# A change to a kernel

A Trainium2 kernel in raw Bass. Each change is traced through the code before it is run; then its result is given, and at the end why.

## The inputs

From the reference program:

~~~python
D_MODEL = 1024
BATCH = 1
SEQ = 1024
DEPTH = 1
DEC_BATCH = 8
DEC_SEQ = 1
PAST_LEN = 8192
PAGE_SIZE = 128
D_MIX = D_MODEL
C_A = D_MIX // 2
C_B = D_MIX - C_A
HEAD_A = 64
H_A = C_A // HEAD_A
LORA_DECAY = 32
LORA_AAA = 32
LORA_GATE = 96
N_SHIFT = 3 * C_A + LORA_DECAY + LORA_AAA + LORA_GATE
N_IN = N_SHIFT + 2 * C_B
SPLIT_A = (C_A, 2 * C_A, 3 * C_A, 3 * C_A + LORA_DECAY, 3 * C_A + LORA_DECAY + LORA_AAA)
CONV_W = 4
LRU_BLOCKS = 8
LRU_BW = C_B // LRU_BLOCKS
LRU_C = 8.0
N_GROUPS = 4
EXP_PER_GROUP = 4
N_EXPERTS = N_GROUPS * EXP_PER_GROUP
TOP_K = 2
D_EXPERT = 256
ALPHA = (2 * DEPTH) ** 0.25
BETA = (8 * DEPTH) ** -0.25
LN_EPS = 1e-5
GN_EPS = 64e-5
kernel_name = "hymba_rwkv7_rglru_hmoe_deepnorm_step"
~~~

The reference program's inputs, by name, type and shape:

~~~text
x_prompt: float32 [1, 1024, 1024]
x_sample: float32 [8, 1, 1024]
c_prompt: float32 [1, 1024]
c_sample: float32 [8, 1024]
state_wkv: float32 [1, 8, 8, 64, 64]
state_shift: float32 [1, 8, 1024]
state_conv: float32 [1, 8, 3, 512]
state_lru: float32 [1, 8, 512]
w_ada: float32 [1, 1024, 6144]
b_ada: float32 [1, 6144]
w_in: float32 [1, 1024, 2720]
mu_shift: float32 [1, 1696]
w0: float32 [1, 512]
w_decay_up: float32 [1, 32, 512]
a0: float32 [1, 512]
w_a_up: float32 [1, 32, 512]
w_g_up: float32 [1, 96, 512]
k_k: float32 [1, 512]
k_a: float32 [1, 512]
r_k: float32 [1, 8, 64]
lnx_gain: float32 [1, 512]
lnx_bias: float32 [1, 512]
conv_w: float32 [1, 4, 512]
conv_b: float32 [1, 512]
w_rgate: float32 [1, 8, 64, 64]
b_rgate: float32 [1, 512]
w_igate: float32 [1, 8, 64, 64]
b_igate: float32 [1, 512]
lru_lambda: float32 [1, 512]
w_out: float32 [1, 1024, 1024]
ln1_gain: float32 [1, 1024]
ln1_bias: float32 [1, 1024]
w_router_group: float32 [1, 1024, 4]
b_router_group: float32 [1, 4]
w_router_expert: float32 [1, 1024, 16]
b_router_expert: float32 [1, 16]
w_exp_gate: float32 [1, 16, 1024, 256]
w_exp_up: float32 [1, 16, 1024, 256]
w_exp_down: float32 [1, 16, 256, 1024]
ln2_gain: float32 [1, 1024]
ln2_bias: float32 [1, 1024]
~~~

## The kernel

This version passes the check below. Parts that the changes do not touch are left out, as marked.

~~~python
from contextlib import ExitStack
import numpy as np
import concourse.bass as bass
from concourse import mybir
ALU = mybir.AluOpType
ACT = mybir.ActivationFunctionType
F32 = mybir.dt.float32
I32 = mybir.dt.int32
U32 = mybir.dt.uint32
AX_X = mybir.AxisListType.X
P = 128
D_MODEL = 1024
KC = D_MODEL // P
SEQ = 1024
DEC = 8
NTOK = SEQ + DEC
NCOL = NTOK + DEC
NJ = 4
HEAD = 64
CHUNK = 64
HALF = 512
GRP = 256
PAD = 3
# ... lines 24 to 37 left out
class Signal:
    def __init__(self, ctx, nc, name):
        self.sem = ctx.enter_context(nc.semaphore(name))
        self.n = 0
    def on(self, ins, k=1):
        ins.then_inc(self.sem, k)
        self.n += k
# ... lines 45 to 50 stand in the diff
    h2_scr = nc.dram_tensor("h2_scr", (NTOK, D_MODEL), F32, kind="Internal").ap()
    slot_scr = nc.dram_tensor("slot_scr", (STEPS * P, D_MODEL), F32, kind="Internal").ap()
    with ExitStack() as ctx:
        def sb(name, shape, stack=ctx):
            return stack.enter_context(nc.sbuf_tensor(name, shape, F32))
        def sem(name):
            return ctx.enter_context(nc.semaphore(name))
        ps = ctx.enter_context(nc.psum_tensor("ps", [P, 8, 512], F32))
        arena = ctx.enter_context(nc.sbuf_tensor("arena", [P, ARENA], F32))
        at = [0]
        def take(n):
            at[0] += n
            assert at[0] <= ARENA
            return arena[:, at[0] - n:at[0]]
# ... lines 65 to 70 left out
        ident = take(P)
        blk_ones = take(P)
        blk_mean = take(P)
# ... lines 74 to 81 stand in the diff
        iota_t = take(STEPS + 1)
        falling = take(4)
        diff_s = take(DEC)
        tok_id = take(9)
        valid = take(9)
# ... lines 87 to 97 left out
        rs = take(1)
# ... lines 99 to 133 left out
        def names(*ns):
            return {n: sem(n) for n in ns}
        h = names("up_mm", "gate_mm", "k_turns", "bonus_mm", "y_turns",
# ... lines 137 to 147 stand in the diff
        SAMP = {}
        for who, steps in (("pe", ("s_up", "s_norm", "s_gates", "s_bonmm", "s_turn", "s_yturn", "s_mean", "s_var")),
# ... lines 150 to 196 left out
        chain_v = Signal(ctx, nc, "chain_v")
        chain_a = Signal(ctx, nc, "chain_a")
        chain_p = Signal(ctx, nc, "chain_p")
        pk, pr, pv, prec = (take(PAD + NCOL) for _ in range(4))
        pwa = take(PAD + NCOL)[0:64]
        pgd = take(PAD + NCOL)[0:96]
        win = v3(take(3 * KC * P), 3)
# ... lines 204 to 210 left out
        kept, ARs = [], []
        for n in range(2):
            o = (2 + 8 * n) * HALF
            kept.append([work[:, o + i * HALF:o + (i + 1) * HALF] for i in range(8)])
            ARs.append(work[:, o:o + 2 * HALF].rearrange("p (w t) -> p w t", w=2))
        GB = 5888
# ... lines 217 to 227 stand in the diff
                    nonlocal o
                    o += n
# ... lines 230 to 244 stand in the diff
                self.vb = take(512)
                self.vtok = self.vb[:, 0:256].rearrange("p (a t) -> p a t", a=2)
# ... lines 247 to 256 stand in the diff
                [grpb[:, NMOD * i:NMOD * (i + 1)] for i in range(2)])
        brow0 = grpb[:, 9984:9984 + 512]
        mrow0 = grpb[:, 10496:10496 + 512]
# ... lines 260 to 266 left out
        at[0] = base
# ... lines 268 to 307 left out
        at[0] = late
# ... lines 309 to 315 left out
        at[0] = late
# ... lines 317 to 330 left out
        V, A, T, G = nc.vector, nc.scalar, nc.tensor, nc.gpsimd
        HV = {**h, **g_, **samp}
# ... lines 333 to 340 left out
        def _(sp):
# ... lines 342 to 348 left out
            for n in range(3):
                sp.dma_start(win[:, n % 3, :], w_in[n]).then_inc(ld_win[n % 3], 16)
            def load_win(n):
                sp.wait_ge(win_mm, 3 * (n - 3 + 2) + 3)
                sp.dma_start(win[:, n % 3, :], w_in[n]).then_inc(ld_win[n % 3], 16)
# ... lines 354 to 357 left out
            for u in range(2 * KC):
# ... lines 359 to 362 left out
                if u == 10:
# ... lines 364 to 371 stand in the diff
                sp.dma_start(wout[:, k, :], w_out[k]).then_inc(ld_wout, 16)
            sp.wait_ge(HV["half_done"], 2 * NJ)
            sp.wait_ge(HV["y_out"], 4 * NJ)
# ... lines 375 to 418 left out
        def _(pool):
            def link(ins):
                chain_p.on(ins)
                pool.wait_ge(chain_p.sem, chain_p.n)
            def select(t, pattern, op, base, cm):
                link(G.affine_select(out=t, in_=t, compare_op=op, fill=0.0, base=base, pattern=pattern,
                                     channel_multiplier=cm))
            def same_block(t, size):
# ... lines 427 to 435 stand in the diff
                for dst, src in ((rg, w_rg), (ig, w_ig)):
                    r0 = slice(64 * n, 64 * n + 64)
                    pool.dma_start(dst[r0, :, r0], src[:, r0, :].rearrange("j c d -> c j d")).then_inc(ld_samp, 16)
            link(G.memset(ones, 1.0))
            link(G.memset(eps[:, 1:2], GN_EPS))
            G.memset(eps[:, 0:1], LN_EPS).then_inc(consts_ready, 1)
# ... lines 442 to 465 stand in the diff
            link(G.iota(iota_t, [[P, STEPS + 1]], base=0, channel_multiplier=0, allow_small_or_imprecise_dtypes=True))
            link(G.iota(tok_id, [[P, 9]], base=0, channel_multiplier=1, allow_small_or_imprecise_dtypes=True))
            link(G.iota(falling, [[-1, 4]], base=4, channel_multiplier=0, allow_small_or_imprecise_dtypes=True))
            select(valid[:, 8:9], [[1, 1]], ALU.is_ge, DEC - 1, -1)
            select(tok_id[:, 8:9], [[1, 1]], ALU.is_ge, DEC - 1, -1)
            G.tensor_scalar(blk_mean, blk_ones, 1.0 / HEAD, None, ALU.mult).then_inc(consts_ready, 1)
# ... lines 472 to 478 left out
            def mod_rows(r):
                pool.wait_ge(mod_out, r + 1)
                link(G.tensor_tensor(mrow[:, r, :], mrow[:, r, :], brow[:, r, :], ALU.add))
                for c in range(4):
                    n = ((0, 0, 2, 2), (1, 1, 3, 3))[r][c]
                    pool.dma_start(mod_scr[n, :, 512 * (c % 2):512 * (c % 2) + 512],
# ... lines 485 to 492 stand in the diff
            pool.wait_ge(win_mm, 3 * (5 * NJ + 2))
# ... lines 494 to 496 left out
            pool.wait_ge(HV["y_out"], 16)
# ... lines 498 to 503 left out
            for n, q in enumerate((0, 1, 2, 4, 5)):
                src = flat[q].rearrange("(r k) -> r k", k=HEAD).unsqueeze(1).to_broadcast([64, 2, HEAD])
                pool.dma_start(s_row[:, n, :], src).then_inc(HV["s_rows"], 16)
            pool.dma_start(s_vr, flat[3].rearrange("(r k) -> r k", k=32)).then_inc(HV["s_rows"], 16)
            def modulate(i):
                rt = TILES[i][1]
                src = rowb if i < 8 else rows_s
# ... lines 511 to 516 left out
                G.tensor_tensor(n2[0:rt, i % 2, :], n2[0:rt, i % 2, :], src[0:rt, 2, :], ALU.add).then_inc(h2_ready, 1)
# ... lines 518 to 543 left out
            def finish(i):
                rt = TILES[i][1]
                pool.wait_ge(y_normed, i + 1)
                G.tensor_tensor(fz[i][0:rt], fz[i][0:rt], lnr[0:rt, 3, :], ALU.add).then_inc(y_ready, 1)
# ... lines 548 to 559 left out
        def _(pe):
# ... lines 561 to 581 left out
            for m in range(4):
                tr_ = T.transpose(bank[6][:, P * m:P * m + P], mrow0[:, P * m:P * m + P], ident)
            tr_.then_inc(xn_turned, 1)
            pe.wait_ge(consts_ready, 3)
# ... lines 586 to 602 stand in the diff
                            pe.wait_ge(mod_out, 1)
                        pe.wait_ge(ld_ada[u % 2], 16 * (u // 2 + 1))
                        mod_mms(u % KC, ada[u % 2])
                    if beside:
                        beside(c)
# ... lines 608 to 613 left out
            project(0, lambda k: wlo[:, k, 0:64], 64)
            project(1, lambda k: wlo[:, k, 64:160], 96)
            pe.wait_ge(ld_const, 16 * 9)
# ... lines 617 to 626 stand in the diff
                    if c == 0:
# ... lines 628 to 636 left out
                    if c == 1:
                        pe.wait_ge(HV["ta_ready"], 2 * j + 2)
                        pe.wait_ge(HV["sq_ready"], 2 * j + 2)
                        for n in range(8):
# ... lines 641 to 646 stand in the diff
                            for hh in range(2):
                                mm = T.matmul(bank[4 + 2 * (n // 4)][HEAD * hh:HEAD * hh + HEAD, P * (n % 4):P * (n % 4) + P],
# ... lines 649 to 654 stand in the diff
                            pe.wait_ge(HV["gates_tanh"], 2 * j + hf + 1)
                            pe.wait_ge(HV["rkp_ready"], 2 * j + hf + 1)
                            T.matmul(bank[3 + 2 * hf], blk_ones, kept[hf][7], start=True,
# ... lines 658 to 672 stand in the diff
                    it = 2 * j + hf
                    t0 = PAD + hf * HALF
                    AR0, AR1, bb, k2, Bh, Kh, eP, rkp = kept[hf]
                    AR = ARs[hf]
                    def heads():
                        for hh in range(2):
                            for a in range(2):
                                yield hh, a, slice(HEAD * hh, HEAD * hh + HEAD)
                    def stage(g, name, waits, products):
                        gi = 2 * it + g
                        for w in waits:
                            pe.wait_ge(HV[w], gi + 1)
# ... lines 685 to 692 stand in the diff
                        return slice(grp[g].c0 + P * a, grp[g].c0 + P * a + P)
                    def grams(m, n, g, src):
                        q = grp[g]
# ... lines 696 to 698 left out
                        mm.then_inc(HV[("gram_b", "gram_k")[n]], 1)
# ... lines 700 to 703 left out
                    else:
                        pe.wait_ge(HV["y_roots"], 2 * it)
# ... lines 706 to 718 stand in the diff
                        v0 = PAD + m * HALF + q.c0
                        pe.wait_ge(HV["ak_out"], 4 * j + 2 * m + g + 1)
                        for a in range(2):
                            for b_, o, src in ((2, 0, AR0_[:, toks(g, a)]), (2, 256, Kh_[:, toks(g, a)]),
                                               (3, 0, pv[:, v0 + P * a:v0 + P * a + P]),
# ... lines 724 to 778 stand in the diff
                                q.btok[HEAD * c:HEAD * c + HEAD, a, :]) for a in range(2) for c in range(2)])
                    def y_products(g):
                        q = grp[g]
# ... lines 782 to 786 left out
                    def state_step(g, n):
                        q = grp[g]
                        gi = 2 * it + g
                        if n == 0:
                            pe.wait_ge(HV["tt_out"], gi + 1)
                            pe.wait_ge(HV["rh_out"], gi + 1)
# ... lines 793 to 804 left out
                        t_ = slice(P * a + HEAD * c, P * a + HEAD * c + HEAD)
                        T.matmul(q.bank(1)[:, t_], S[:, n % 2, :], q.rh[:, t_], start=False,
                                 stop=(n == 3), skip_group_check=True)
                        T.matmul(out, q.tt[:, c, a, :], S[:, n % 2, :], start=False, stop=True).then_inc(state_mm, 1)
# ... lines 809 to 814 left out
                    pe.wait_ge(HV["y_out"], 2 * it + 1)
# ... lines 816 to 821 left out
                    if hf == 0:
                        grams(1, 1, 0, kept[1][3])
                    state_step(1, 3)
# ... lines 825 to 833 stand in the diff
                        mm = T.matmul(bank[5][:, 2 * n:2 * n + 2], tmp[:, P * n:P * n + P], one_head(blk_mean),
# ... lines 835 to 840 left out
                    pe.wait_ge(HV["y_sums"], 2 * it + 2)
# ... lines 842 to 899 left out
            for i in range(1, 9):
                if i == 4:
                    pe.wait_ge(HV["s_yrow"], 16)
                    T.transpose(bank[7][:, 0:SN], s_yrow, ident[0:SN, 0:SN]).then_inc(SAMP["s_yturn"][0], 1)
# ... lines 904 to 996 left out
        def _(act):
            def link(ins):
                chain_a.on(ins)
                act.wait_ge(chain_a.sem, chain_a.n)
# ... lines 1001 to 1013 left out
            def turned_out(i):
                r0, rt = TILES[i]
                act.wait_ge(xn_turned, i + 1)
                A.activation(hT[:, 4:8, r0:r0 + rt],
                             ps[:, 1 + 2 * (i % 3), :].rearrange("p (k t) -> p k t", k=4)[:, :, 0:rt],
                             ACT.Copy).then_inc(ht_act, 1)
# ... lines 1020 to 1030 left out
            for k in HT_ACT:
                last = A.activation(hT[:, k, 0:SEQ], hT[:, k, 0:SEQ], ACT.Identity, bias=modT[:, k, 0:1],
                                    scale=modT[:, 8 + k, 0:1])
            last.then_inc(ht_act, 1)
            def chunk_out(n, c, dst, gate=None):
                c0, w = COLS[c]
                act.wait_ge(win_mm, 3 * n + c + 1)
                if gate is None:
                    A.activation(dst[:, PAD + c0:PAD + c0 + w], ps[0:dst.shape[0], c, 0:w], ACT.Copy).then_inc(win_out, 1)
# ... lines 1040 to 1044 left out
            def project_out(n, dst, beside=None, gate=None):
                for c in range(3):
                    chunk_out(n, c, dst, gate)
                    u = 3 * n + c
                    if u in (KC - 1, 2 * KC - 1):
                        act.wait_ge(mod_mm, KC + u + 1)
                        A.activation(mrow[:, u // KC, :], ps[:, 7, :], ACT.Copy).then_inc(mod_out, 1)
                    if beside:
                        beside(c)
# ... lines 1054 to 1059 left out
            for j in range(NJ):
                def decays_norms(c):
                    if c == 0:
                        for hf in range(2):
                            sq, lam, cum, eN, aa, kk = prep_bufs[hf]
# ... lines 1065 to 1076 left out
                    if c == 2:
                        for hf in range(2):
                            sq, lam, cum, eN, aa, kk = prep_bufs[hf]
                            act.wait_ge(HV["cum_ready"], 2 * j + hf + 1)
                            A.activation(kept[hf][6], cum, ACT.Exp)
                            A.activation(lam, lam, ACT.Exp)
                            A.activation(eN, cum, ACT.Exp, scale=-1.0).then_inc(HV["exp_ready"], 1)
# ... lines 1084 to 1092 stand in the diff
                    act.wait_ge(HV["gate_mm"], 2 * j + hf + 1)
                    link(A.activation(tr, ps[:, 3 + 2 * hf, :], ACT.Tanh, scale=0.5, bias=dcol(D_RG, j)))
# ... lines 1095 to 1104 left out
                for hf in range(2):
                    it = 2 * j + hf
                    eP = kept[hf][6]
# ... lines 1108 to 1115 stand in the diff
                        A.activation(q.vb, q.bank(3), ACT.Copy)
# ... lines 1117 to 1134 stand in the diff
                        A.activation(Y[:, q.c0:q.c0 + GRP], q.bank(1)[:, 0:GRP], ACT.Copy).then_inc(HV["y_out"], 1)
                        if g == 0 and hf and j < NJ - 1:
                            chunk_out(7 + 5 * j, 0, pk)
                    act.wait_ge(HV["y_sums"], 2 * it + 1)
# ... lines 1139 to 1141 left out
                    act.wait_ge(HV["y_turns"], 3 * it + 2)
# ... lines 1143 to 1145 left out
            def tile_act(dst, src, f, scale, bias):
                for j in range(NJ):
                    s_ = dcol(scale, j) if isinstance(scale, int) else scale
                    last = A.activation(dst[:, j, :], src(j), f, scale=s_, bias=dcol(bias, j))
# ... lines 1150 to 1155 left out
            A.activation(s_g, ps[:, 6, 0:SN].rearrange("p (j b) -> p j b", j=NJ), ACT.Copy).then_inc(SAMP["s_wa"][0], 1)
# ... lines 1157 to 1168 left out
            def h2t_copy(i):
# ... lines 1170 to 1173 left out
                for n in range(2):
                    last = A.activation(h2t[:, 4 * n:4 * n + 4, 0:rt],
                                        ps[:, 4 + n, :].rearrange("p (k t) -> p k t", k=4)[:, :, 0:rt], ACT.Copy)
                last.then_inc(h2t_out, 1)
# ... lines 1178 to 1197 left out
            def rows_copy(s, b):
                act.wait_ge(xg_turned, s + 1)
                A.activation(xgt[b].rearrange("p k t -> p (k t)"), ps[:, 0:2, :].rearrange("p b x -> p (b x)"),
                             ACT.Copy).then_inc(xgt_out, 1)
# ... lines 1202 to 1232 left out
            for i, (r0, rt) in enumerate(TILES):
                for a in range(2):
                    last = A.activation(wdiag[i][:, P * a:P * a + P], ident, ACT.Identity, scale=rt_s[5 + a][:, i:i + 1])
# ... lines 1236 to 1243 left out
        def _(dve):
            def link(ins):
                chain_v.on(ins)
                dve.wait_ge(chain_v.sem, chain_v.n)
            def lag(ins):
                chain_v.on(ins)
                dve.wait_ge(chain_v.sem, chain_v.n - 1)
# ... lines 1251 to 1255 left out
            TT, TS, STT = V.tensor_tensor, V.tensor_scalar, V.scalar_tensor_tensor
# ... lines 1257 to 1314 left out
            V.memset(rs, 0.0).then_inc(lora_shifted, 1)
            dve.wait_ge(lora_tanh, 2)
            done(TS(pgd[:, PAD:S1], pgd[:, PAD:S1], 0.5, 0.5, ALU.mult, ALU.add), lora_ready, 1)
            for j in range(NJ):
                def shift_tile(q, b_, mu):
# ... lines 1320 to 1323 left out
                    for o, n, before_, d_ in parts:
                        dst = psm[:, q, j, :] if n == DEC else b_[:, o:o + n]
                        last = STT(out=dst, in0=d_, scalar=pcol(mu, j), in1=b_[:, o:o + n], op0=ALU.mult, op1=ALU.add)
# ... lines 1327 to 1338 left out
                for n1, cols, sq, lam, cum, eN, aa, kk, AR0, AR1, bb, k2, Bh, Kh, eP, rkp in halves:
                    dve.wait_ge(HV["ta_ready"], n1)
# ... lines 1341 to 1358 left out
                for n1, cols, sq, lam, cum, eN, aa, kk, AR0, AR1, bb, k2, Bh, Kh, eP, rkp in halves:
                    lag(TT(bb, kk, aa, ALU.mult))
                for n1, cols, sq, lam, cum, eN, aa, kk, AR0, AR1, bb, k2, Bh, Kh, eP, rkp in halves:
# ... lines 1362 to 1368 stand in the diff
                link(shift_tile(1, pr, MU_R))
                for n1, cols, sq, lam, cum, eN, aa, kk, AR0, AR1, bb, k2, Bh, Kh, eP, rkp in halves:
# ... lines 1371 to 1405 left out
                for n in range(2):
                    o = PAD + n * HALF
                    dve.wait_ge(HV["bonus_mm"], 2 * j + n + 1)
                    TT(kept[n][7], ps[:, 3 + 2 * n, :], pv[:, o:o + HALF], ALU.mult).then_inc(HV["bonus_out"], 1)
# ... lines 1410 to 1418 left out
                for n, (xc, tr, ti, t2, hs) in enumerate(lru_bufs):
                    y_ = yT[:, NJ + j, HALF * n:HALF * n + HALF]
                    last = TT(y_, hs, y_, ALU.mult)
                done(last, HV["prep_done"], j + 1)
                for hf in range(2):
                    it = 2 * j + hf
                    n1 = it + 1
# ... lines 1426 to 1435 stand in the diff
                        TT(q.dtg.rearrange("p h a w t -> p (h a) (w t)"),
                           banks2(gi % 2, 0, 512).rearrange("p b (a x) -> p (b a) x", a=2),
                           mask_dt.rearrange("p w t -> p (w t)").unsqueeze(1).to_broadcast([P, 4, 256]),
                           ALU.mult).then_inc(HV["dt_out"], 1)
                    def strict_k(gi):
                        q = grp[gi % 2]
                        dve.wait_ge(HV["gram_k"], gi + 1)
                        TT(q.ak.rearrange("p h a w t -> p (h a) (w t)"),
# ... lines 1444 to 1452 stand in the diff
                        strict_k(2 * it)
                    else:
# ... lines 1455 to 1481 stand in the diff
                        dve.wait_ge(HV["rt_mm"], gi)
                        TT(q.rh, AR1[:, q.c0:q.c0 + GRP], q.bank(0)[:, 0:GRP], ALU.add).then_inc(HV["rh_out"], 1)
                        link(TT(q.tt, banks2(g, 2, 256).rearrange("p c (a t) -> p c a t", a=2),
                                blk_ones.unsqueeze(1).unsqueeze(1).to_broadcast([P, 2, 2, P]), ALU.mult))
                        for n in range(4):
                            t_ = q.tt[:, n % 2, n // 2, :]
                            end = q.c0 + CHUNK * n + CHUNK - 1
                            last = STT(out=t_, in0=ident, scalar=eP[:, end:end + 1], in1=t_, op0=ALU.mult, op1=ALU.add)
                        last.then_inc(HV["tt_out"], 1)
                    def next_state(g, n):
                        dve.wait_ge(state_mm, 4 * (2 * it + g) + n + 1)
# ... lines 1493 to 1507 left out
                    dve.wait_ge(HV["y_turns"], 3 * it + 1)
                    TT(Y, Y, ps[:, 4, :], ALU.subtract).then_inc(HV["y_sums"], 1)
                    if hf:
                        dve.wait_ge(state_out, 8 * (it + 1))
                        lag(V.tensor_copy(sfin[:, j, :], S[:, 0, :]))
                    dve.wait_ge(HV["y_roots"], 2 * it + 2)
                    V.reciprocal(gnorm, gnorm).then_inc(HV["y_sums"], 1)
                    parts = [slice(GRP * g, GRP * g + GRP) for g in range(2)]
                    dve.wait_ge(HV["y_turns"], 3 * it + 3)
# ... lines 1517 to 1764 left out
def kernel(x_prompt, x_sample, c_prompt, c_sample, state_wkv, state_shift, state_conv, state_lru,
# ... lines 1766 to 1773 left out
    def rows(w):
# ... lines 1775 to 1781 left out
    at = {"k": ca, "r": 0, "v": 2 * ca, "rec": sh + ca, "gate": sh}
# ... lines 1783 to 1838 left out
~~~

## The check

Each version is built for the chip and then run in the instruction-level simulator with its race detector on. The run must end, and the outputs must be finite and agree with the reference within bounds. A version can fail by a data race, a semaphore race, a deadlock, NaN or inf, wrong values, a read of memory that it has not written, or a refusal by the build. The simulator fills memory that was never written with NaN and refuses most reads of bytes that still belong to an earlier tile. The race detector takes semaphore waits and drains, with what follows from them, as order. Queue order serves between TensorE's matmuls and transposes, except in the row-tile case below; on another engine it does not order a compute instruction's write after an earlier compute instruction's read, whatever the distance. It also counts as data races, when nothing orders them, two engines on one PSUM bank and 32-partition quadrant, reads included; two matmuls from different row tiles of one tiling mode into one bank and quadrant; and two Pool instructions in which different Q7 cores both read or both write the same 16 partitions, the cores being counted from each operand's start partition. A wait on an engine's compute instruction covers its earlier compute instructions. Most reads of SBUF or PSUM bytes last written under another tensor's name are refused, padding included.

## Change 1, to the kernel above

~~~diff
--- before.py
+++ after.py
@@ -45,6 +45,7 @@
 def build(nc, x_all, c_t, shift_t, wkv0, conv0, lru0, state_conv, w_ada, b_ada, w_in, w_lo, prm, mu_lo,
           w_wa_up, w_g_up, w_rg, w_ig, w_out, ln_rows, w_rt, b_rt, w_gu, w_dn,
           y_all, wkvp_o, wkvs_o, shift_o, conv_o, convs_o, lru_o):
+    lane_scr = nc.dram_tensor("lane_scr", (64, 1024), F32, kind="Internal").ap()
     q_scr = nc.dram_tensor("q_scr", (6, 32, P), F32, kind="Internal").ap()
     y_scr = nc.dram_tensor("y_scr", (32, P), F32, kind="Internal").ap()
     mod_scr = nc.dram_tensor("mod_scr", (4, 9, D_MODEL), F32, kind="Internal").ap()
@@ -74,8 +75,6 @@
         ones = take(P)
         mask_dt = v3(take(2 * P), 2)
         mask_ak = v3(take(2 * P), 2)
-        mask_d = take(P)
-        mask_e = take(P)
         before = take(P)
         iota_p = take(P)
         iota_s = take(STEPS)
@@ -137,11 +136,11 @@
                   "ta_ready", "sq_ready", "nrm_ready", "exp_ready", "gates_tanh",
                   "lru_exp", "lru_mult", "kinv_ready", "conv_ready", "cum_ready", "q_ready",
                   "rkp_ready", "prep_done", "shifted", "bonus_out", "y_sums", "y_roots", "half_done")
-        g_ = names("gram_b", "gram_k", "gram_l", "turned", "akv_mm", "d2_mm", "p2_mm", "p3_mm", "p4_mm",
-                   "f_mm", "z1_mm", "z2_mm", "rt_mm",
-                   "dt_out", "ak_out", "de_out", "tok_out", "akv_out", "d2_out", "d4_out", "d8_out",
-                   "p1_out", "p2_out", "p3_out", "nt_out", "f_out", "z0_out", "f2_out", "z1_out",
-                   "z2_out", "rh_out", "tt_out", "y_out")
+        g_ = names("gram_b", "gram_k", "gram_d", "turned", "akv_mm", "u_mm", "w_mm", "z_mm", "rt_mm",
+                   "bb_ready", "dt_out", "ak_out", "d_out", "tok_out", "akv_out", "solved",
+                   "u_out", "w_out", "z_out", "rh_out", "tt_out", "y_out")
+        lane_in = sem("lane_in")
+        p_in = sem("p_in")
         state_mm = sem("state_mm")
         state_out = sem("state_out")
         s_zero = sem("s_zero")
@@ -217,11 +216,16 @@
         grpb = take(2 * GB)
         gbuf = [grpb[:, i * HALF:(i + 1) * HALF] for i in range(22)]
         lru_bufs = [gbuf[5 * n:5 * n + 5] for n in range(2)]
-        prep_bufs = [gbuf[10 + 6 * n:16 + 6 * n] for n in range(2)]
+        prep_bufs = [[gbuf[10 + 5 * n], gbuf[11 + 5 * n], gbuf[12 + 5 * n], gbuf[20 + n], gbuf[13 + 5 * n], gbuf[14 + 5 * n]]
+                     for n in range(2)]
+        pinv_flat = grpb[:, 5120:7168]
+        lanes = grpb[0:64, 7168:8192]
+        lane_tmp = grpb[0:64, 8192:8448]
+        diag = grpb[:, 8192:10240]
         wlo = grpb[:, 4096:4096 + KC * 160].rearrange("p (k m) -> p k m", k=KC)
         class Grp:
             def __init__(self, g):
-                o = g * GB
+                o = (0, 8448)[g]
                 self.c0 = g * GRP
                 self.b = 4 * g
                 def take(n):
@@ -230,15 +234,6 @@
                     return grpb[:, o - n:o]
                 self.dtg = take(1024).rearrange("p (h a w t) -> p h a w t", h=2, a=2, w=2)
                 self.ak = take(1024).rearrange("p (h a w t) -> p h a w t", h=2, a=2, w=2)
-                self.ab_flat = take(1024)
-                self.a = self.ab_flat[:, 0:512].rearrange("p (h a t) -> p h a t", h=2, a=2)
-                self.bt = self.ab_flat[:, 512:1024].rearrange("p (h a t) -> p h a t", h=2, a=2)
-                d = take(512)
-                self.d = d.rearrange("p (h a t) -> p h a t", h=2, a=2)
-                self.tt = d.rearrange("p (c a t) -> p c a t", c=2, a=2)
-                self.e = take(512).rearrange("p (h a t) -> p h a t", h=2, a=2)
-                self.p_flat = take(512)
-                self.p = self.p_flat.rearrange("p (h a t) -> p h a t", h=2, a=2)
                 self.z_flat = take(512)
                 self.z = self.z_flat.rearrange("p (w a h t) -> p w a h t", w=2, a=2, h=2)
                 self.zt = self.z_flat.rearrange("p (w a t) -> p w a t", w=2, a=2)
@@ -247,10 +242,21 @@
                 self.btok = self.vb[:, 256:512].rearrange("p (a t) -> p a t", a=2)
                 self.kflat = take(256)
                 self.ktok = self.kflat.rearrange("p (a t) -> p a t", a=2)
-                self.rh = self.p_flat[:, 0:256]
+                o = (7168, 3328)[g]
+                self.tt = take(512).rearrange("p (c a t) -> p c a t", c=2, a=2)
+                self.rh = take(256)
+                self.u_flat = take(512)
+                self.u = self.u_flat.rearrange("p (w a h t) -> p w a h t", w=2, a=2, h=2)
             def bank(self, i):
                 return ps[:, self.b + i, :]
         grp = [Grp(0), Grp(1)]
+        def pinv(hf, g):
+            o = 512 * (2 * hf + g)
+            return pinv_flat[:, o:o + 512].rearrange("p (h a t) -> p h a t", h=2, a=2)
+        def diag_block(t, b):
+            return t[32 * b:32 * b + 32, :].rearrange("s (u t) -> s u t", t=P)[:, :, 32 * b:32 * b + 32]
+        def lane_block(b):
+            return lane_scr[16 * b:16 * b + 16, :].rearrange("u (s t) -> s u t", t=32)
         yT_flat = arena[:, yT_at:yT_at + KC * NTOK]
         ada0 = ([yT_flat[:, NMOD * i:NMOD * (i + 1)] for i in range(4)] +
                 [work[:, 5 * D_MODEL + NMOD * i:5 * D_MODEL + NMOD * (i + 1)] for i in range(2)] +
@@ -364,8 +370,25 @@
                     load_win(3)
                 if u == 13:
                     load_win(4)
-            for n in range(5, 5 * NJ):
-                load_win(n)
+            for j in range(NJ):
+                if j < NJ - 1:
+                    load_win(5 * j + 5)
+                sp.wait_ge(HV["d_out"], 4 * j + 4)
+                for b in range(4):
+                    sp.dma_start(lane_block(b), diag_block(diag, b)).then_inc(lane_in, 16)
+                sp.wait_ge(lane_in, 80 * j + 64)
+                sp.dma_start(lanes, lane_scr).then_inc(lane_in, 16)
+                if j < NJ - 1:
+                    load_win(5 * j + 6)
+                    load_win(5 * j + 7)
+                sp.wait_ge(HV["solved"], j + 1)
+                sp.dma_start(lane_scr, lanes).then_inc(p_in, 16)
+                sp.wait_ge(p_in, 80 * j + 16)
+                for b in range(4):
+                    sp.dma_start(diag_block(pinv_flat, b), lane_block(b)).then_inc(p_in, 16)
+                if j < NJ - 1:
+                    load_win(5 * j + 8)
+                    load_win(5 * j + 9)
             sp.wait_ge(win_mm, 3 * (5 * NJ + 2))
             sp.wait_ge(outs, 16 * 5)
             for k in range(KC):
@@ -427,9 +450,9 @@
                 v = t.rearrange("p (n c) -> p n c", c=size)
                 select(v, [[-size, P // size], [0, size]], ALU.is_ge, 0, 1)
                 select(v, [[size, P // size], [0, size]], ALU.is_ge, size - 1, -1)
-            def later_block(t, size):
+            def earlier_block(t, size):
                 v = t.rearrange("p (n c) -> p n c", c=size)
-                select(v, [[-size, P // size], [0, size]], ALU.is_ge, -size, 1)
+                select(v, [[size, P // size], [0, size]], ALU.is_gt, 0, -1)
             for t in (rg, ig):
                 link(G.memset(t, 0.0))
             for n in range(2):
@@ -442,24 +465,20 @@
             link(G.memset(ident, 1.0))
             G.affine_select(out=ident, in_=ident, compare_op=ALU.is_equal, fill=0.0, base=0, pattern=[[-1, P]],
                             channel_multiplier=1).then_inc(consts_ready, 1)
-            for t in (blk_ones, mask_dt[:, 0], mask_dt[:, 1], mask_ak[:, 0], mask_d, mask_e, before, valid):
+            for t in (blk_ones, mask_dt[:, 0], mask_dt[:, 1], mask_ak[:, 0], before, valid):
                 link(G.memset(t, 1.0))
             link(G.memset(reset, 1.0))
             link(G.memset(reset.rearrange("p (c t) -> p c t", t=CHUNK)[:, :, 0:1], 0.0))
             for t in (pk, pr, pv, prec, pwa, pgd):
                 link(G.memset(t[:, 0:PAD], 0.0))
             same_block(blk_ones, HEAD)
-            same_block(mask_dt[:, 0], 16)
-            select(mask_dt[:, 0], [[1, P]], ALU.is_gt, 0, -1)
+            same_block(mask_dt[:, 0], CHUNK)
+            earlier_block(mask_dt[:, 0], 32)
             same_block(mask_dt[:, 1], CHUNK)
             select(mask_dt[:, 1], [[1, P]], ALU.is_ge, 0, -1)
             same_block(mask_ak[:, 0], CHUNK)
             select(mask_ak[:, 0], [[1, P]], ALU.is_gt, 0, -1)
             link(G.tensor_copy(mask_ak[:, 1], mask_dt[:, 1]))
-            same_block(mask_d, 16)
-            select(mask_d, [[-1, P]], ALU.is_gt, 0, 1)
-            same_block(mask_e, CHUNK)
-            later_block(mask_e, 16)
             select(before, [[1, P]], ALU.is_gt, 0, -1)
             link(G.iota(iota_p, [[1, P]], base=0, channel_multiplier=0, allow_small_or_imprecise_dtypes=True))
             link(G.iota(iota_s, [[1, STEPS]], base=0, channel_multiplier=0, allow_small_or_imprecise_dtypes=True))
@@ -485,8 +504,23 @@
                                    mrow[32 * c:32 * c + 9, r, :]).then_inc(row_stored, 16)
             mod_rows(0)
             for j in range(NJ):
+                pool.wait_ge(HV["bb_ready"], j + 1)
+                link(G.memset(pinv_flat, 0.0))
                 pool.wait_ge(win_out, 6 + 15 * j + 9)
                 pool.dma_start(conv_o[j], prec[:, PAD + SEQ - 3:PAD + NTOK]).then_inc(outs, 16)
+                pool.wait_ge(lane_in, 80 * (j + 1))
+                m = lanes.rearrange("l (s t) -> l s t", t=32)
+                select(m, [[-1, 32], [1, 32]], ALU.is_gt, 0, 0)
+                link(G.memset(lanes[:, 0:1024:33], 1.0))
+                for k in range(1, 31):
+                    w = 31 - k
+                    prod = lane_tmp[:, 0:k * w].rearrange("l (s t) -> l s t", t=w)
+                    link(G.tensor_tensor(prod, m[:, 0:k, k:k + 1].to_broadcast([64, k, w]),
+                                         m[:, k:k + 1, k + 1:32].to_broadcast([64, k, w]), ALU.mult))
+                    last = G.tensor_tensor(m[:, 0:k, k + 1:32], m[:, 0:k, k + 1:32], prod, ALU.add)
+                    if k < 30:
+                        link(last)
+                last.then_inc(HV["solved"], 1)
                 if j == 0:
                     mod_rows(1)
                     pool.wait_ge(row_stored, 16 * 8)
@@ -586,17 +620,19 @@
             pe.wait_ge(ht_dve, 10)
             pe.wait_ge(ht_act, 10)
             pe.wait_ge(ld_prev, 16)
-            def project_chunk(n, c, lhs, rows):
+            def project_chunk(n, c, lhs, rows, amid=None):
                 c0, w = COLS[c]
                 if n:
                     pe.wait_ge(win_out, 3 * (n - 1) + c + 1)
                 for k in range(KC):
+                    if k == KC // 2 and amid:
+                        amid(c)
                     mm = T.matmul(ps[0:rows, c, 0:w], lhs(k), hT[:, k, c0:c0 + w],
                                   start=(k == 0), stop=(k == KC - 1))
                 mm.then_inc(win_mm, 1)
-            def project(n, lhs, rows, beside=None):
+            def project(n, lhs, rows, beside=None, amid=None):
                 for c in range(3):
-                    project_chunk(n, c, lhs, rows)
+                    project_chunk(n, c, lhs, rows, amid)
                     u = 3 * n + c
                     if u < 2 * KC:
                         if u == KC:
@@ -617,10 +653,10 @@
             pe.wait_ge(ld_samp, 16 * 4)
             for j in range(NJ):
                 js = slice(P * j, P * j + P)
-                def project_tile(q, beside=None):
+                def project_tile(q, beside=None, amid=None):
                     n = 5 * j + q
                     pe.wait_ge(ld_win[n % 3], 16 * (n // 3 + 1))
-                    project(n + 2, lambda k: win[:, n % 3, P * k:P * k + P], P, beside)
+                    project(n + 2, lambda k: win[:, n % 3, P * k:P * k + P], P, beside, amid)
                 def one_head(t):
                     return t.rearrange("p (h c) -> p h c", c=HEAD)[:, :, 0]
                 def norms(c):
@@ -641,6 +677,7 @@
                             mm = T.matmul(bank[3][:, 2 * n:2 * n + 2], prep_bufs[n // 4][0][:, P * (n % 4):P * (n % 4) + P],
                                           one_head(blk_ones), start=True, stop=True)
                         mm.then_inc(HV["k_turns"], 1)
+                def spread(c):
                     if c == 2:
                         pe.wait_ge(HV["kinv_ready"], j + 1)
                         for n in range(8):
@@ -649,6 +686,17 @@
                                               knorm[:, 2 * n + hh:2 * n + hh + 1].to_broadcast([P, HEAD]), ident,
                                               start=True, stop=True)
                         mm.then_inc(HV["k_turns"], 1)
+                def diagonals(c):
+                    if c == 0:
+                        pe.wait_ge(HV["bb_ready"], j + 1)
+                        for n in range(4):
+                            for hh in range(2):
+                                for a in range(2):
+                                    r = slice(HEAD * hh, HEAD * hh + HEAD)
+                                    t_ = slice(GRP * (n % 2) + P * a, GRP * (n % 2) + P * a + P)
+                                    mm = T.matmul(bank[3 + n][:, P * (2 * hh + a):P * (2 * hh + a) + P],
+                                                  kept[n // 2][2][r, t_], kept[n // 2][0][r, t_], start=True, stop=True)
+                            mm.then_inc(HV["gram_d"], 1)
                 def bonuses(c):
                     if c == 0:
                         for hf in range(2):
@@ -658,15 +706,17 @@
                                      stop=True).then_inc(HV["bonus_mm"], 1)
                 if j == 0:
                     project_tile(0)
-                project_tile(1, norms)
-                project_tile(2)
+                project_tile(1, norms, spread)
+                project_tile(2, diagonals)
                 project_tile(3)
                 for hf in range(2):
                     xc = lru_bufs[hf][0]
                     pe.wait_ge(HV["conv_ready"], 2 * j + hf + 1)
+                    pe.wait_ge(HV["d_out"], 4 * j + 4)
                     T.matmul(bank[3 + 2 * hf], rg[:, j, :], xc, start=True, stop=True)
                     T.matmul(bank[4 + 2 * hf], ig[:, j, :], xc, start=True, stop=True).then_inc(HV["gate_mm"], 1)
                 project_tile(4, bonuses)
+                pe.wait_ge(lane_in, 80 * (j + 1))
                 pe.wait_ge(HV["bonus_out"], 2 * j + 2)
                 pe.wait_ge(win_out, 3 * (5 * j + 7))
                 for hf in range(2):
@@ -685,8 +735,6 @@
                         for out, lhs, rhs in products:
                             mm = T.matmul(out, lhs, rhs, start=True, stop=True)
                         mm.then_inc(HV[name], 1)
-                    def unit(g, b):
-                        return grp[g].bank(b).rearrange("p (h a t) -> p h a t", h=2, a=2)
                     def zunit(g, b):
                         return grp[g].bank(b).rearrange("p (w a h t) -> p w a h t", w=2, a=2, h=2)
                     def toks(g, a):
@@ -706,13 +754,6 @@
                         grams(1, 0, 1, bb)
                         pe.wait_ge(HV["half_done"], it)
                     grams(hf, 1, 1, k2)
-                    def gram_a(m, g):
-                        AR0_, bb_ = kept[m][0], kept[m][2]
-                        pe.wait_ge(HV["dt_out"], 4 * j + 2 * m + g + 1)
-                        for hh, a, r in heads():
-                            mm = T.matmul(grp[g].bank(hh)[:, P * a:P * a + P], AR0_[r, toks(g, a)], bb_[r, toks(g, a)],
-                                          start=True, stop=True)
-                        mm.then_inc(HV["gram_l"], 1)
                     def turn(m, g):
                         q = grp[g]
                         AR0_, Bh_, Kh_ = kept[m][0], kept[m][4], kept[m][5]
@@ -724,55 +765,31 @@
                                                (3, 256, Bh_[:, toks(g, a)])):
                                 mm = T.transpose(q.bank(b_)[:, o + P * a:o + P * a + P], src, ident)
                         mm.then_inc(HV["turned"], 1)
-                    for g in range(hf, 2):
-                        gram_a(hf, g)
                     if hf == 0:
                         pe.wait_ge(HV["prep_done"], j + 1)
                     for g in range(hf, 2):
                         turn(hf, g)
                     for g in range(2):
                         q = grp[g]
-                        stage(g, "d2_mm", ("de_out",),
-                              [(unit(g, 0)[:, hh, a], q.dtg[:, hh, a, 0, :], q.d[:, hh, a]) for hh, a, r in heads()] +
-                              [(unit(g, 1)[:, hh, a], q.d[:, hh, a], q.dtg[:, hh, a, 0, :]) for hh, a, r in heads()])
-                    for g in range(2):
-                        q = grp[g]
                         stage(g, "akv_mm", ("tok_out",),
                               [(q.bank(3)[:, P * a + HEAD * hh:P * a + HEAD * hh + HEAD], q.ak[:, hh, a, 0, :],
                                 q.vtok[:, a, HEAD * hh:HEAD * hh + HEAD]) for hh, a, r in heads()])
+                    pe.wait_ge(p_in, 80 * (j + 1))
                     for g in range(2):
                         q = grp[g]
-                        stage(g, "p2_mm", ("d2_out", "p1_out"),
-                              [(unit(g, 2)[:, hh, a], q.a[:, hh, a], q.p[:, hh, a]) for hh, a, r in heads()] +
-                              [(unit(g, 0)[:, hh, a], q.bt[:, hh, a], q.a[:, hh, a]) for hh, a, r in heads()] +
-                              [(unit(g, 1)[:, hh, a], q.a[:, hh, a], q.bt[:, hh, a]) for hh, a, r in heads()])
+                        stage(g, "u_mm", ("dt_out", "akv_out"),
+                              [(zunit(g, 0)[:, :, a, hh], pinv(hf, g)[:, hh, a], q.z[:, :, a, hh]) for hh, a, r in heads()])
                     for g in range(2):
                         q = grp[g]
-                        stage(g, "p3_mm", ("d4_out", "p2_out"),
-                              [(unit(g, 2)[:, hh, a], q.a[:, hh, a], q.p[:, hh, a]) for hh, a, r in heads()] +
-                              [(unit(g, 0)[:, hh, a], q.bt[:, hh, a], q.a[:, hh, a]) for hh, a, r in heads()])
+                        stage(g, "w_mm", ("u_out",),
+                              [(zunit(g, 1)[:, :, a, hh], q.dtg[:, hh, a, 0, :], q.u[:, :, a, hh]) for hh, a, r in heads()])
                     for g in range(2):
                         q = grp[g]
-                        stage(g, "p4_mm", ("d8_out", "p3_out"),
-                              [(unit(g, 2)[:, hh, a], q.a[:, hh, a], q.p[:, hh, a]) for hh, a, r in heads()])
+                        stage(g, "z_mm", ("w_out",),
+                              [(zunit(g, 2)[:, :, a, hh], pinv(hf, g)[:, hh, a], q.z[:, :, a, hh]) for hh, a, r in heads()])
                     for g in range(2):
                         q = grp[g]
-                        stage(g, "f_mm", ("nt_out", "akv_out"),
-                              [(unit(g, 0)[:, hh, a], q.p[:, hh, a], q.e[:, hh, a]) for hh, a, r in heads()] +
-                              [(unit(g, 1)[:, hh, a], q.e[:, hh, a], q.p[:, hh, a]) for hh, a, r in heads()] +
-                              [(zunit(g, 2)[:, :, a, hh], q.p[:, hh, a], q.z[:, :, a, hh]) for hh, a, r in heads()])
-                    for g in range(2):
-                        q = grp[g]
-                        stage(g, "z1_mm", ("f_out", "z0_out"),
-                              [(unit(g, 0)[:, hh, a], q.a[:, hh, a], q.bt[:, hh, a]) for hh, a, r in heads()] +
-                              [(zunit(g, 2)[:, :, a, hh], q.bt[:, hh, a], q.z[:, :, a, hh]) for hh, a, r in heads()])
-                    for g in range(2):
-                        q = grp[g]
-                        stage(g, "z2_mm", ("f2_out", "z1_out"),
-                              [(zunit(g, 1)[:, :, a, hh], q.a[:, hh, a], q.z[:, :, a, hh]) for hh, a, r in heads()])
-                    for g in range(2):
-                        q = grp[g]
-                        stage(g, "rt_mm", ("z2_out",),
+                        stage(g, "rt_mm", ("z_out",),
                               [(q.bank(0)[r, P * a:P * a + P], q.z[:, 0, a, hh, :], q.dtg[:, hh, a, 1, :])
                                for hh, a, r in heads()] +
                               [(q.bank(2 + c)[:, P * a:P * a + P], q.zt[HEAD * c:HEAD * c + HEAD, 0, a, :],
@@ -825,9 +842,7 @@
                     T.matmul(bank[6], g_up[:, js], pgd[:, t0:t0 + HALF], start=True, stop=True)
                     pe.wait_ge(HV["y_out"], 2 * it + 2)
                     T.matmul(bank[4], blk_mean, Y, start=True, stop=True).then_inc(HV["y_turns"], 1)
-                    if hf == 0:
-                        gram_a(1, 0)
-                    elif j < NJ - 1:
+                    if hf and j < NJ - 1:
                         keys_chunk(j + 1, 1)
                     pe.wait_ge(HV["y_roots"], 2 * it + 1)
                     for n in range(4):
@@ -1084,9 +1099,14 @@
                 if j == 0:
                     project_out(2, pk)
                 project_out(3 + 5 * j, pr, decays_norms)
+                def diagonals_out(c):
+                    if c == 0:
+                        for n in range(4):
+                            act.wait_ge(HV["gram_d"], 4 * j + n + 1)
+                            A.activation(diag[:, 512 * n:512 * n + 512], ps[:, 3 + n, :], ACT.Copy).then_inc(HV["d_out"], 1)
                 if j:
                     act.wait_ge(outs, 16 * (2 + j))
-                project_out(4 + 5 * j, prec)
+                project_out(4 + 5 * j, prec, diagonals_out)
                 project_out(5 + 5 * j, pv)
                 for hf in range(2):
                     xc, tr, ti, t2, hs = lru_bufs[hf]
@@ -1108,8 +1128,6 @@
                     def out(g, name, wait, dst, src):
                         act.wait_ge(HV[wait], 2 * it + g + 1)
                         A.activation(dst, src, ACT.Copy).then_inc(HV[name], 1)
-                    def two(g, b):
-                        return ps[:, 4 * g + b:4 * g + b + 2, :].rearrange("p b x -> p (b x)")
                     for g in range(2):
                         q = grp[g]
                         act.wait_ge(HV["turned"], 2 * it + g + 1)
@@ -1117,18 +1135,12 @@
                         A.activation(q.kflat, q.bank(2)[:, 256:512], ACT.Copy)
                         A.activation(q.z_flat[:, 0:256], q.bank(2)[:, 0:256], ACT.Copy).then_inc(HV["tok_out"], 1)
                     for g in range(2):
-                        out(g, "d2_out", "d2_mm", grp[g].ab_flat, two(g, 0))
-                    for g in range(2):
                         q = grp[g]
                         out(g, "akv_out", "akv_mm", q.z_flat[:, 256:512], q.bank(3)[:, 0:256])
                     for g in range(2):
-                        out(g, "d4_out", "p2_mm", grp[g].ab_flat, two(g, 0))
+                        out(g, "u_out", "u_mm", grp[g].u_flat, grp[g].bank(0))
                     for g in range(2):
-                        out(g, "d8_out", "p3_mm", grp[g].ab_flat[:, 0:512], grp[g].bank(0))
-                    for g in range(2):
-                        out(g, "f_out", "f_mm", grp[g].ab_flat, two(g, 0))
-                    for g in range(2):
-                        out(g, "f2_out", "z1_mm", grp[g].ab_flat[:, 0:512], grp[g].bank(0))
+                        out(g, "z_out", "z_mm", grp[g].z_flat, grp[g].bank(2))
                     for g in range(2):
                         q = grp[g]
                         act.wait_ge(state_mm, 4 * (2 * it + g + 1))
@@ -1362,7 +1374,9 @@
                     dve.wait_ge(HV["exp_ready"], n1)
                     lag(STT(out=AR0, in0=kk, scalar=-1.0, in1=lam, op0=ALU.mult, op1=ALU.mult))
                 for n1, cols, sq, lam, cum, eN, aa, kk, AR0, AR1, bb, k2, Bh, Kh, eP, rkp in halves:
-                    lag(TT(bb, bb, eN, ALU.mult))
+                    chain_v.on(TT(bb, bb, eN, ALU.mult))
+                    dve.wait_ge(chain_v.sem, chain_v.n - (n1 % 2))
+                V.memset(rs, 0.0).then_inc(HV["bb_ready"], 1)
                 for n1, cols, sq, lam, cum, eN, aa, kk, AR0, AR1, bb, k2, Bh, Kh, eP, rkp in halves:
                     lag(TT(chunks(Bh), chunks(bb), ends(eP), ALU.mult))
                 dve.wait_ge(win_out, 6 + 15 * j + 6)
@@ -1426,10 +1440,6 @@
                     AR0, AR1, bb, k2, Bh, Kh, eP, rkp = kept[hf]
                     def banks2(g, b_, w):
                         return ps[:, 4 * g + b_:4 * g + b_ + 2, 0:w]
-                    def four(m):
-                        return m.unsqueeze(1).to_broadcast([P, 4, P])
-                    def v4(ap):
-                        return ap.rearrange("p h a t -> p (h a) t")
                     def strict_b(gi):
                         q = grp[gi % 2]
                         dve.wait_ge(HV["gram_b"], gi + 1)
@@ -1444,9 +1454,6 @@
                            banks2(gi % 2, 2, 512).rearrange("p b (a x) -> p (b a) x", a=2),
                            mask_ak.rearrange("p w t -> p (w t)").unsqueeze(1).to_broadcast([P, 4, 256]),
                            ALU.mult).then_inc(HV["ak_out"], 1)
-                        dve.wait_ge(HV["dt_out"], gi + 1)
-                        TT(v4(q.p), q.dtg[:, :, :, 0, :].rearrange("p h a t -> p (h a) t"), four(ident),
-                           ALU.add).then_inc(HV["p1_out"], 1)
                     if hf == 0:
                         strict_b(2 * it)
                         strict_b(2 * it + 1)
@@ -1455,27 +1462,8 @@
                         strict_b(2 * it + 1)
                     strict_k(2 * it + 1)
                     for g in range(2):
-                        q = grp[g]
-                        gi = 2 * it + g + 1
-                        dve.wait_ge(HV["gram_l"], gi)
-                        src = banks2(g, 0, 256).rearrange("p b (a t) -> p b a t", a=2)
-                        m4 = [m.unsqueeze(1).unsqueeze(1).to_broadcast([P, 2, 2, P]) for m in (mask_d, mask_e)]
-                        TT(q.d, src, m4[0], ALU.mult)
-                        TT(q.e, src, m4[1], ALU.mult).then_inc(HV["de_out"], 1)
-                    for mm_, out_, b_ in (("p2_mm", "p2_out", 2), ("p3_mm", "p3_out", 2), ("p4_mm", "nt_out", 2)):
-                        for g in range(2):
-                            gi = 2 * it + g + 1
-                            dve.wait_ge(HV[mm_], gi)
-                            TT(grp[g].p_flat, grp[g].p_flat, grp[g].bank(b_), ALU.add).then_inc(HV[out_], 1)
-                    for g in range(2):
-                        gi = 2 * it + g + 1
-                        dve.wait_ge(HV["f_mm"], gi)
-                        V.tensor_copy(grp[g].z_flat, grp[g].bank(2)).then_inc(HV["z0_out"], 1)
-                    for mm_, out_, b_ in (("z1_mm", "z1_out", 2), ("z2_mm", "z2_out", 1)):
-                        for g in range(2):
-                            gi = 2 * it + g + 1
-                            dve.wait_ge(HV[mm_], gi)
-                            TT(grp[g].z_flat, grp[g].z_flat, grp[g].bank(b_), ALU.add).then_inc(HV[out_], 1)
+                        dve.wait_ge(HV["w_mm"], 2 * it + g + 1)
+                        TT(grp[g].z_flat, grp[g].z_flat, grp[g].bank(1), ALU.add).then_inc(HV["w_out"], 1)
                     def transitions(g):
                         q = grp[g]
                         gi = 2 * it + g + 1
~~~

### Trace

1. Inventory, in diff order.
- `lane_scr` (64,1024) DRAM is added, and `mask_d`, `mask_e` go.
- Semaphores: `gram_l`, `d2_mm` and the rest of the doubling chain go. `gram_d`, `bb_ready`, `d_out`, `solved`, `u_*`, `w_*`, `z_*`, `lane_in`, `p_in` come.
- `prep_bufs` is re-mapped. `pinv_flat`, `lanes`, `lane_tmp`, `diag` are laid in `grpb`, and `Grp` offsets change.
- SP: window loads interleave with the lane DMAs.
- Pool: `earlier_block`, new masks, a `pinv_flat` memset and a 30-step solve.
- PE: `amid`, `spread`, `diagonals` (banks 3..6), waits on `d_out`, `lane_in`, `p_in`, and stages u, w, z.
- ACT: `diagonals_out` and copies for u and z. DVE: `bb_ready`, and one add for w.

2. Column layout. Group 0 takes 1024+1024+512+512+256 = 3328 from 0, then 512+256+512 from 7168 to 8448. Group 1 takes 8448 to 11776 = 2*GB, then 3328 to 4608. `pinv_flat` is 5120..7168, and none of these parts overlap each other. `lanes` and `diag` overlap group memory at 7168..10240. `turn` comes after PE's `lane_in` 80*(j+1), by which time diag has been read, but group 0's `tt` at 7168 lies on `lanes`. That is written after `rt_mm`, which follows `p_in`, which follows the `lane_scr <- lanes` DMA. Closed by `pe.wait_ge(p_in, 80 * (j + 1))`.

3. Do early group writes hit the Pool solve? `vb`, `ak`, `dtg`, `z` and `kflat` of group 0 end at 3328. Group 1 starts at 8448, and `lane_tmp` ends at 8448. Adjacent and disjoint.

4. `prep_bufs`: n=0 uses buffers 10,11,12,20,13,14 and n=1 uses 15,16,17,21,18,19. So `eN` sits at 20 and 21, outside pinv, lanes and diag. Pool's memset covers `sq`, `lam`, `cum`, `aa` of half 0. It waits for `bb_ready`, after DVE's waits on `exp_ready` and its products with `aa` and `lam`. Any later `aa` reader would be in left-out lines, so nothing is claimed there.

5. Does `bb_ready` cover both `bb` products? For odd n1 the wait is chain_v.n-1, and for even n1 it is chain_v.n. The memset of `rs` thus follows both completions.

6. Solve algebra. The select keeps t-s>0, and `0:1024:33` is 32 diagonal elements. Step k adds m[s,k]*m[k,t] to rows below k. Row k is still the original and column k already holds all paths through smaller indices, so after k=30 it is (I-D)^-1. Product size k*(31-k) peaks at 240, within 256. Each step is linked except the last, which increments `solved`. All operands start at partition 0, so the cores match.

7. Mask and stages. `earlier_block` keeps 32n-p>0, so p is in an earlier 32-block, inside the same 64-chunk. Then u=P^T R, w=R+E^T u, z=P^T w. With two 32-blocks per chunk this is the exact solution. The lane index 16b+u, u=4n+2hh+a, matches `pinv(hf, g)` with n=2hf+g. Values agree.

8. DMAs. `diag_block` has partitions in dim 0 and steps along the row after it, which is legal. Counts per j: 64 then 80 on `lane_in`, 16 then 80 on `p_in`, each waited in full before the next dependent DMA. The next write of `lane_scr` follows `d_out` 4j+8, whose matmuls follow PE's `p_in` wait.

9. Deadlock? SP for j=0: load 5 waits `win_mm` 15 (tile 2 done). `d_out` 4 comes from `diagonals`, beside tile 2 at c=0. Loads 6 and 7 wait 18 and 21 (tiles 3 and 4), with windows 3 and 4 already loaded. Load 8 waits 24, tile 5, whose window is in. PE's `bb_ready` needs `exp_ready` from ACT at c==2 of tile 1, already issued. `spread` needs `kinv_ready`, whose sums came at c==1. No cycle shows; j=1 shifts the numbers by 15.

10. `diagonals` on PE. The loops give, for n=0:
 - hh=0: `kept[0][2][0:64, ...]` with `kept[0][0][0:64, ...]` into `bank[3][:, 0:128]` and `[:, 128:256]`;
 - hh=1: the same tensors at `[64:128, ...]` into `bank[3][:, 256:384]` and `[:, 384:512]`.
 Each has K=64 and M=128. The first pair occupies row tile 0, the second row tile 64, both over all four quadrants of bank 3.

11. Is there an order between these? The only `pe.wait_ge` in the function is `bb_ready`, before the loops. The increment `gram_d` comes after all four. Columns are disjoint, but the collision is per bank and quadrant. The Trainium skill's PSUM page says that two TensorE writes from different row tiles of one tiling mode into one bank and quadrant raise `PSUM_COLLISION`. Its TensorE page describes such tiles as overlapping in the array. Queue order does not serve across row tiles of one tiling mode within one bank and quadrant. The n=0, a=1, hh=0 matmul and the n=0, a=0, hh=1 matmul are neighbours with nothing between.

12. Does other code place heads the same way? The removed `gram_a` used `bank(hh)`, one bank per row tile. The `rt_mm` products split by c use `bank(2 + c)`. The new `u_mm`, `w_mm`, `z_mm` share a bank between heads, but their `pinv`, `dtg` and `z` operands span all 128 partitions, so there is one row position. Only `diagonals` mixes two row tiles in a bank. It recurs in banks 4, 5 and 6.

13. Other bank sharing there: `bonuses` and gates use banks 3..6 after `d_out` 4j+4, and ACT reads bank 3+n after `gram_d` 4j+n+1. Those pairs are ordered.

14. Weighing: the algebra, counts, layout and DMA round trip hold on the printed lines. The row-tile conflict in bank 3 is met at j=0, n=0, on every schedule, before the lanes are even moved. The forecast is a data race reported on PSUM bank 3 between the head 0 and head 1 matmuls of `diagonals`.

Verdict before the run: it fails with a data race (chance of passing: 5 in 100).

### Result

The version failed with a data race.

~~~text
PsumBankConflict: PSUM bank conflict (core 0): PE WRITE(ps) and the earlier PE WRITE(ps) both use PSUM bank 3, partitions 0-31, and nothing orders them: the earlier instruction is PE instruction #294 and engine PE is only synchronized with PE instructions through #276. PSUM collision: two Tensor Engine matmuls from different row tiles (stationary operands at SBUF partitions 0 and 64, tiling mode 64x128) write the same PSUM bank quadrant (partitions 0-127 and 0-127) without ordering. The PE array runs different row tiles of one tiling mode concurrently; on trn2 this is NRT error 1004 (PSUM_COLLISION) at 4 or more fp32 columns per matmul and silently wrong sums at 1-2 columns.
Prior Instruction I-1649 :  PE Matmult out=[dt.float32@ps_set+1664:[[4096, 128], [1, 128]]] in=[dt.float32@arena_set+32265:[[53000, 64], [1, 128]], dt.float32@arena_set+33289:[[53000, 64], [1, 128]]] start_tensor_calc=True stop_tensor_calc=True tile_size=(64, 128) tile_position=(0, 0) 
Current Instruction I-1650 :  PE Matmult out=[dt.float32@ps_set+1792:[[4096, 128], [1, 128]]] in=[dt.float32@arena_set+3424137:[[53000, 64], [1, 128]], dt.float32@arena_set+3425161:[[53000, 64], [1, 128]]] start_tensor_calc=True stop_tensor_calc=True tile_size=(64, 128) tile_position=(64, 0) 
~~~

## Trying a fix

Steps 10 and 11 found it: I-1649 (tile position 0, columns from 128) and I-1650 (position 64, columns from 256) share bank 3, #294 being unsynchronized past #276. Each head needs its own banks; `pinv` must follow that block order. Regrouping needs no added wait.

~~~diff
--- before.py
+++ after.py
@@ -252,6 +252,6 @@
         grp = [Grp(0), Grp(1)]
         def pinv(hf, g):
-            o = 512 * (2 * hf + g)
-            return pinv_flat[:, o:o + 512].rearrange("p (h a t) -> p h a t", h=2, a=2)
+            o = 512 * hf + 256 * g
+            return pinv_flat.rearrange("p (h x) -> p h x", h=2)[:, :, o:o + 256].rearrange("p h (a t) -> p h a t", a=2)
         def diag_block(t, b):
             return t[32 * b:32 * b + 32, :].rearrange("s (u t) -> s u t", t=P)[:, :, 32 * b:32 * b + 32]
@@ -691,10 +691,11 @@
                         pe.wait_ge(HV["bb_ready"], j + 1)
                         for n in range(4):
-                            for hh in range(2):
+                            hh, m = n // 2, n % 2
+                            r = slice(HEAD * hh, HEAD * hh + HEAD)
+                            for g in range(2):
                                 for a in range(2):
-                                    r = slice(HEAD * hh, HEAD * hh + HEAD)
-                                    t_ = slice(GRP * (n % 2) + P * a, GRP * (n % 2) + P * a + P)
-                                    mm = T.matmul(bank[3 + n][:, P * (2 * hh + a):P * (2 * hh + a) + P],
-                                                  kept[n // 2][2][r, t_], kept[n // 2][0][r, t_], start=True, stop=True)
+                                    t_ = slice(GRP * g + P * a, GRP * g + P * a + P)
+                                    mm = T.matmul(bank[3 + n][:, P * (2 * g + a):P * (2 * g + a) + P],
+                                                  kept[m][2][r, t_], kept[m][0][r, t_], start=True, stop=True)
                             mm.then_inc(HV["gram_d"], 1)
                 def bonuses(c):
~~~

Banks 3 and 4 now take only row tile 0, banks 5 and 6 only row tile 64, with four matmuls per `gram_d` increment as before. Block index 8*hh+4*hf+2*g+a is the same in `diag`, the lanes and `pinv`, so the DMAs stand. The new risk is a wrong index in that view; the larger one is a second fault hidden behind the first, such as a late reader of a preparation buffer in left-out lines. Chance of passing: 77 in 100.

The patched version passed the check.

The run confirms that the patched version passes, though it was not run on a chip. It cures the conflict without an added wait. "Each head needs its own banks" is stricter than the rule: a wait at each switch of row tile within a bank would also order the writes. "Banks 3 and 4 now take only row tile 0" holds within `diagonals`; `q.bank(2 + c)` later puts row tile 64 in bank 3. Eight products of one head now run before the other's, so overlap between neighbouring row tiles is given up except at the switch of heads. Neither hunk was tested alone.

## Why change 1 failed

The deciding rule is in the check's text, and the Trainium skill's PSUM page has it too: two TensorE writes from different row tiles of one tiling mode into one bank and quadrant, with nothing to order them, can collide, even at disjoint columns. Before the change, `gram_a` was protected by `bank(hh)`, one bank per head. A chip would be harmed: at 128 columns per matmul the page gives error 1004.

The trace in hindsight. The forecast was right, and steps 10 and 11 decided it. Recounted and correct: 3328 and 11776 columns, the peak of 240, load waits 15, 18, 21 and 24, and 64/80 and 16/80 on the DMA semaphores.

"Only `diagonals` mixes two row tiles in a bank" in step 12 rests partly on left-out lines, since the matmul in `grams` is not printed. Step 4 leaves later `aa` readers open for the same reason. The patched version keeps the solve, the DMA round trip and the buffer regions, and its pass supports steps 2 to 9 as far as the check reaches. The exception is the index match in step 7, which holds on the printed lines of the failing version but was changed together with `pinv` in the patch.

To carry over. When matmuls from different row tiles of one tiling mode (here K = 64 at start partitions 0 and 64) are packed into PSUM, check that no two row tiles write one bank and quadrant without a wait that covers the earlier matmul, or an explicit drain, between them; disjoint columns and TensorE queue order are not enough. If the bank layout then changes, check that the consumer's index order follows it.
